# Expert up-projection: the last 24 tiles after the gate groups moved to the wide matmul form, with their semaphore counts and the PE, ACT and DVE schedules

A Trainium2 kernel in raw Bass, reviewed for correctness before it was run.

## The reference

~~~python
import math
import jax, jax.numpy as jnp
from jax import lax
import numpy as np
D_MODEL = 1024
BATCH = 1
SEQ = 256
DEPTH = 2
CHUNK = 64
Q_BLOCK = 128
HEAD_DIM = 64
FOX_HEADS = D_MODEL // (2 * HEAD_DIM)
FOX_WIDTH = FOX_HEADS * HEAD_DIM
DIFF_HEADS = D_MODEL // (4 * HEAD_DIM)
DIFF_V_DIM = 2 * HEAD_DIM
DIFF_QK_WIDTH = DIFF_HEADS * 2 * HEAD_DIM
DIFF_OUT = DIFF_HEADS * DIFF_V_DIM
SWA_Q_HEADS = D_MODEL // (2 * HEAD_DIM)
SWA_KV_HEADS = 2
SWA_GROUP = SWA_Q_HEADS // SWA_KV_HEADS
SWA_WINDOW = 128
SWA_CHUNKS = SWA_WINDOW // CHUNK
SWA_Q_WIDTH = SWA_Q_HEADS * HEAD_DIM
SWA_KV_WIDTH = SWA_KV_HEADS * HEAD_DIM
CHK_HEADS = D_MODEL // (2 * HEAD_DIM)
CHK_WIDTH = CHK_HEADS * HEAD_DIM
CHK_LEFT = 8
CHK_BAND = (CHK_LEFT + 1) * CHUNK
CHK_REL_CLIP = 256
EVEN_WIDTHS = (FOX_WIDTH, FOX_WIDTH, FOX_WIDTH, FOX_HEADS, DIFF_QK_WIDTH, DIFF_QK_WIDTH, DIFF_OUT)
EVEN_IN = 3 * FOX_WIDTH + FOX_HEADS + 2 * DIFF_QK_WIDTH + DIFF_OUT
EVEN_OUT = FOX_WIDTH + DIFF_OUT
ODD_WIDTHS = (SWA_Q_WIDTH, SWA_KV_WIDTH, SWA_KV_WIDTH, CHK_WIDTH, CHK_WIDTH, CHK_WIDTH)
ODD_IN = SWA_Q_WIDTH + 2 * SWA_KV_WIDTH + 3 * CHK_WIDTH
ODD_OUT = SWA_Q_WIDTH + CHK_WIDTH
T5_BUCKETS = 32
T5_MAX_DIST = 512
T5_HEADS = SWA_Q_HEADS
PEER_HEADS = 8
PEER_NKEYS = 128
PEER_EXPERTS = PEER_NKEYS * PEER_NKEYS
PEER_TOPK = 16
PEER_DQ = 256
PEER_TOK_BLOCK = 128
NORM_EPS = 1e-6
NEG_INF = -1e30
kernel_name = 'hybrid_chunk_causal_fox_diff_swa_chunked_peer'
def rmsnorm(x, g):
    xf = x.astype(jnp.float32)
    y = xf * lax.rsqrt(jnp.mean(xf * xf, axis=-1, keepdims=True) + NORM_EPS)
    return (y * g.astype(jnp.float32)).astype(x.dtype)
def split_cols(a, widths):
    outs, start = [], 0
    for w in widths:
        outs.append(a[..., start:start + w])
        start += w
    return outs
def t5_bucket(rel):
    nb = T5_BUCKETS // 2
    max_exact = nb // 2
    ret = jnp.where(rel > 0, nb, 0)
    n = jnp.abs(rel)
    nf = jnp.maximum(n, 1).astype(jnp.float32)
    large = max_exact + (jnp.log(nf / max_exact) / math.log(T5_MAX_DIST / max_exact)
                         * (nb - max_exact)).astype(jnp.int32)
    large = jnp.minimum(large, nb - 1)
    return ret + jnp.where(n < max_exact, n, large)
def even_mixer(h, w_in, w_out, f_bias, lam_vecs, subln_g, t5_table, layer_idx):
    b, s, _ = h.shape
    nqb = s // Q_BLOCK
    f32 = jnp.float32
    proj = jnp.einsum('bsd,de->bse', h, w_in)
    fq, fk, fv, fg, dq, dk, dv = split_cols(proj, EVEN_WIDTHS)
    fq = fq.reshape(b, s, FOX_HEADS, HEAD_DIM)
    fk = fk.reshape(b, s, FOX_HEADS, HEAD_DIM)
    fv = fv.reshape(b, s, FOX_HEADS, HEAD_DIM)
    log_f = jax.nn.log_sigmoid(fg.astype(f32) + f_bias.astype(f32))
    cum_f = jnp.cumsum(log_f, axis=1)
    cum_fk = cum_f.transpose(0, 2, 1)
    dq = dq.reshape(b, s, DIFF_HEADS, 2, HEAD_DIM)
    dk = dk.reshape(b, s, DIFF_HEADS, 2, HEAD_DIM)
    dv = dv.reshape(b, s, DIFF_HEADS, DIFF_V_DIM)
    lv = lam_vecs.astype(f32)
    lam_init = 0.8 - 0.6 * math.exp(-0.3 * layer_idx)
    lam = jnp.exp(jnp.sum(lv[0] * lv[1])) - jnp.exp(jnp.sum(lv[2] * lv[3])) + lam_init
    kpos = jnp.arange(s)
    kchunk = kpos // CHUNK
    t5_d = t5_table[:, :DIFF_HEADS].T.astype(f32)
    scale = HEAD_DIM ** -0.5
    def to_blocks(a):
        return jnp.moveaxis(a.reshape((b, nqb, Q_BLOCK) + a.shape[2:]), 1, 0)
    def block(args):
        fq_i, cf_i, dq_i, qpos = args
        sf = jnp.einsum('bqhd,bkhd->bhqk', fq_i, fk, preferred_element_type=f32) * scale
        sf = sf + cf_i.transpose(0, 2, 1)[..., None] - cum_fk[:, :, None, :]
        sf = jnp.where(kpos[None, :] <= qpos[:, None], sf, NEG_INF)
        pf = jax.nn.softmax(sf, axis=-1).astype(fv.dtype)
        of = jnp.einsum('bhqk,bkhd->bqhd', pf, fv)
        sd = jnp.einsum('bqhmd,bkhmd->bhmqk', dq_i, dk, preferred_element_type=f32) * scale
        sd = sd + t5_d[:, t5_bucket(kpos[None, :] - qpos[:, None])][None, :, None]
        sd = jnp.where(kchunk[None, :] <= (qpos // CHUNK)[:, None], sd, NEG_INF)
        pd = jax.nn.softmax(sd, axis=-1)
        pd = (pd[:, :, 0] - lam * pd[:, :, 1]).astype(dv.dtype)
        od = jnp.einsum('bhqk,bkhe->bqhe', pd, dv)
        od = rmsnorm(od, subln_g) * (1.0 - lam_init)
        return (of.reshape(b, Q_BLOCK, FOX_WIDTH), od.reshape(b, Q_BLOCK, DIFF_OUT).astype(of.dtype))
    qpos_blocks = kpos.reshape(nqb, Q_BLOCK)
    of, od = lax.map(block, (to_blocks(fq), to_blocks(cum_f), to_blocks(dq), qpos_blocks))
    of = jnp.moveaxis(of, 0, 1).reshape(b, s, FOX_WIDTH)
    od = jnp.moveaxis(od, 0, 1).reshape(b, s, DIFF_OUT)
    return jnp.einsum('bse,ed->bsd', jnp.concatenate([of, od], axis=-1), w_out)
def odd_mixer(h, w_in, w_out, sinks, rel_table, t5_table):
    b, s, _ = h.shape
    nc = s // CHUNK
    f32 = jnp.float32
    proj = jnp.einsum('bsd,de->bse', h, w_in)
    sq, sk, sv, cq, ck, cv = split_cols(proj, ODD_WIDTHS)
    scale = HEAD_DIM ** -0.5
    ci = jnp.arange(CHUNK)
    band = SWA_CHUNKS * CHUNK
    q = sq.reshape(b, nc, CHUNK, SWA_KV_HEADS, SWA_GROUP, HEAD_DIM)
    def band_gather(a):
        ap = jnp.pad(a, ((0, 0), ((SWA_CHUNKS - 1) * CHUNK, 0), (0, 0), (0, 0)))
        ap = ap.reshape(b, nc + SWA_CHUNKS - 1, CHUNK, SWA_KV_HEADS, HEAD_DIM)
        return jnp.concatenate([ap[:, j:j + nc] for j in range(SWA_CHUNKS)], axis=2)
    kb = band_gather(sk.reshape(b, s, SWA_KV_HEADS, HEAD_DIM))
    vb = band_gather(sv.reshape(b, s, SWA_KV_HEADS, HEAD_DIM))
    jpos = jnp.arange(band)
    rel = jpos[None, :] - (SWA_CHUNKS - 1) * CHUNK - ci[:, None]
    t5b = t5_table.astype(f32)[t5_bucket(rel)].transpose(2, 0, 1).reshape(SWA_KV_HEADS, SWA_GROUP, CHUNK, band)
    valid = (jnp.arange(nc)[:, None] * CHUNK - (SWA_CHUNKS - 1) * CHUNK + jpos[None, :]) >= 0
    sc = jnp.einsum('bcikgd,bcjkd->bkgcij', q, kb, preferred_element_type=f32) * scale
    sc = sc + t5b[:, :, None]
    sc = jnp.where(valid[:, None, :], sc, NEG_INF)
    sink = sinks.astype(f32).reshape(SWA_KV_HEADS, SWA_GROUP)[None, :, :, None, None, None]
    m = jnp.maximum(jnp.max(sc, axis=-1, keepdims=True), sink)
    e = jnp.exp(sc - m)
    p = e / (jnp.sum(e, axis=-1, keepdims=True) + jnp.exp(sink - m))
    oc = jnp.einsum('bkgcij,bcjkd->bcikgd', p.astype(sv.dtype), vb).reshape(b, s, SWA_Q_WIDTH)
    qd = jnp.moveaxis(cq.reshape(b, nc, CHUNK, CHK_HEADS, HEAD_DIM), 1, 0)
    pad = CHK_LEFT * CHUNK
    kp = jnp.pad(ck.reshape(b, s, CHK_HEADS, HEAD_DIM), ((0, 0), (pad, 0), (0, 0), (0, 0)))
    vp = jnp.pad(cv.reshape(b, s, CHK_HEADS, HEAD_DIM), ((0, 0), (pad, 0), (0, 0), (0, 0)))
    jb = jnp.arange(CHK_BAND)
    rel_d = pad + ci[:, None] - jb[None, :]
    bias_d = rel_table.astype(f32)[jnp.clip(rel_d, -CHK_REL_CLIP, CHK_REL_CLIP) + CHK_REL_CLIP].transpose(2, 0, 1)
    def chunk_step(args):
        q_c, c_idx = args
        k_c = lax.dynamic_slice_in_dim(kp, c_idx * CHUNK, CHK_BAND, axis=1)
        v_c = lax.dynamic_slice_in_dim(vp, c_idx * CHUNK, CHK_BAND, axis=1)
        s_c = jnp.einsum('bihd,bjhd->bhij', q_c, k_c, preferred_element_type=f32) * scale + bias_d
        s_c = jnp.where((c_idx * CHUNK - pad + jb) >= 0, s_c, NEG_INF)
        p_c = jax.nn.softmax(s_c, axis=-1).astype(v_c.dtype)
        return jnp.einsum('bhij,bjhd->bihd', p_c, v_c).reshape(b, CHUNK, CHK_WIDTH)
    od = lax.map(chunk_step, (qd, jnp.arange(nc)))
    od = jnp.moveaxis(od, 0, 1).reshape(b, s, CHK_WIDTH)
    return jnp.einsum('bse,ed->bsd', jnp.concatenate([oc, od], axis=-1), w_out)
def peer(h, w_q, sub_keys, u_tab, v_tab):
    b, s, d = h.shape
    t = b * s
    f32 = jnp.float32
    xt = h.reshape(t, d)
    q = jnp.einsum('td,de->te', xt, w_q).reshape(t, PEER_HEADS, 2, PEER_DQ // 2)
    sc = jnp.einsum('thpd,hpnd->thpn', q, sub_keys, preferred_element_type=f32)
    v1, i1 = lax.top_k(sc[:, :, 0], PEER_TOPK)
    v2, i2 = lax.top_k(sc[:, :, 1], PEER_TOPK)
    cand = (v1[..., :, None] + v2[..., None, :]).reshape(t, PEER_HEADS, PEER_TOPK * PEER_TOPK)
    cand_idx = (i1[..., :, None] * PEER_NKEYS + i2[..., None, :]).reshape(t, PEER_HEADS, PEER_TOPK * PEER_TOPK)
    top_v, top_pos = lax.top_k(cand, PEER_TOPK)
    eidx = jnp.take_along_axis(cand_idx, top_pos, axis=-1)
    gates = jax.nn.softmax(top_v, axis=-1)
    nb = t // PEER_TOK_BLOCK
    hk = PEER_HEADS * PEER_TOPK
    def blk(args):
        xb, ib, gb = args
        a = jnp.einsum('tkd,td->tk', u_tab[ib], xb, preferred_element_type=f32)
        a = jax.nn.gelu(a, approximate=False) * gb
        return jnp.einsum('tk,tkd->td', a.astype(xb.dtype), v_tab[ib])
    out = lax.map(blk, (xt.reshape(nb, PEER_TOK_BLOCK, d),
                        eidx.reshape(nb, PEER_TOK_BLOCK, hk),
                        gates.reshape(nb, PEER_TOK_BLOCK, hk)))
    return out.reshape(b, s, d)
def setup_inputs(seed: int = 0) -> dict:
    key = jax.random.key(seed)
    ks = jax.random.split(key, 24)
    n_even = (DEPTH + 1) // 2
    n_odd = DEPTH // 2
    f32 = jnp.float32
    def nrm(k, shape, sc):
        return jax.random.normal(k, shape, f32) * sc
    inv = D_MODEL ** -0.5
    return {
        'x': nrm(ks[0], (BATCH, SEQ, D_MODEL), 1.0),
        'c': nrm(ks[1], (BATCH, D_MODEL), 1.0),
        't5_bias': nrm(ks[2], (T5_BUCKETS, T5_HEADS), 0.5),
        'norm_mix': 1.0 + nrm(ks[3], (DEPTH, D_MODEL), 0.05),
        'norm_ffn': 1.0 + nrm(ks[4], (DEPTH, D_MODEL), 0.05),
        'w_mod': nrm(ks[5], (DEPTH, D_MODEL, 6 * D_MODEL), 0.5 * inv),
        'b_mod': nrm(ks[6], (DEPTH, 6 * D_MODEL), 0.02),
        'even_w_in': nrm(ks[7], (n_even, D_MODEL, EVEN_IN), inv),
        'even_w_out': nrm(ks[8], (n_even, EVEN_OUT, D_MODEL), EVEN_OUT ** -0.5),
        'fox_f_bias': 3.0 + nrm(ks[9], (n_even, FOX_HEADS), 0.5),
        'diff_lambda': nrm(ks[10], (n_even, 4, HEAD_DIM), 0.1),
        'diff_subln': 1.0 + nrm(ks[11], (n_even, DIFF_V_DIM), 0.05),
        'odd_w_in': nrm(ks[12], (n_odd, D_MODEL, ODD_IN), inv),
        'odd_w_out': nrm(ks[13], (n_odd, ODD_OUT, D_MODEL), ODD_OUT ** -0.5),
        'swa_sinks': nrm(ks[14], (n_odd, SWA_Q_HEADS), 0.5),
        'chunk_rel_bias': nrm(ks[15], (n_odd, 2 * CHK_REL_CLIP + 1, CHK_HEADS), 0.5),
        'peer_w_q': nrm(ks[16], (DEPTH, D_MODEL, PEER_HEADS * PEER_DQ), inv),
        'peer_sub_keys': nrm(ks[17], (DEPTH, PEER_HEADS, 2, PEER_NKEYS, PEER_DQ // 2), (PEER_DQ // 2) ** -0.5),
        'peer_u': nrm(ks[18], (DEPTH, PEER_EXPERTS, D_MODEL), inv),
        'peer_v': nrm(ks[19], (DEPTH, PEER_EXPERTS, D_MODEL), 0.25),
        'final_norm': 1.0 + nrm(ks[20], (D_MODEL,), 0.05),
    }
def reference(x, c, t5_bias, norm_mix, norm_ffn, w_mod, b_mod,
              even_w_in, even_w_out, fox_f_bias, diff_lambda, diff_subln,
              odd_w_in, odd_w_out, swa_sinks, chunk_rel_bias,
              peer_w_q, peer_sub_keys, peer_u, peer_v, final_norm):
    cs = jax.nn.silu(c)
    for l in range(DEPTH):
        mod = jnp.einsum('bd,de->be', cs, w_mod[l]) + b_mod[l]
        sh1, sc1, g1, sh2, sc2, g2 = jnp.split(mod, 6, axis=-1)
        h = rmsnorm(x, norm_mix[l]) * (1.0 + sc1[:, None]) + sh1[:, None]
        j = l // 2
        if l % 2 == 0:
            y = even_mixer(h, even_w_in[j], even_w_out[j], fox_f_bias[j], diff_lambda[j],
                           diff_subln[j], t5_bias, l)
        else:
            y = odd_mixer(h, odd_w_in[j], odd_w_out[j], swa_sinks[j], chunk_rel_bias[j], t5_bias)
        x = x + g1[:, None] * y
        h = rmsnorm(x, norm_ffn[l]) * (1.0 + sc2[:, None]) + sh2[:, None]
        x = x + g2[:, None] * peer(h, peer_w_q[l], peer_sub_keys[l], peer_u[l], peer_v[l])
    return rmsnorm(x, final_norm)
_drawn_inputs = setup_inputs
def setup_inputs(seed=0):
    import zlib
    import numpy as np
    out = dict(_drawn_inputs(seed))
    spreads = {}
    factors = {'norm_mix': 4.233,
     'norm_ffn': 4.187,
     'diff_lambda': 3.19,
     'diff_subln': 5.349,
     'swa_sinks': 64.0,
     'chunk_rel_bias': 3.287}
    for name, (base, spread) in spreads.items():
        noise = np.random.default_rng([zlib.crc32(name.encode()), seed]).standard_normal(out[name].shape)
        drawn = base * np.exp(spread * noise) if base else spread * noise
        out[name] = __import__('jax').numpy.asarray(drawn.astype(out[name].dtype))
    for name, factor in factors.items():
        out[name] = (out[name] * factor).astype(out[name].dtype)
    return out
~~~

## The kernel before

This version passed the check below.

Parts that the change does not touch are left out, as marked.

~~~python
import math
from contextlib import ExitStack
import numpy as np
import concourse.bass as bass
from concourse import mybir
ALU = mybir.AluOpType
ACT = mybir.ActivationFunctionType
F32 = mybir.dt.float32
F32R = mybir.dt.float32r
BF16 = mybir.dt.bfloat16
U32 = mybir.dt.uint32
AX_X = mybir.AxisListType.X
P = 128
D = 1024
KT = D // P
T = 256
TT = T // P
LAYERS = 2
HD = 64
CHUNK = 64
MAPS = 16
MAPW = 3 * P
PH = 8
TOPK = 16
NKEY = 128
NMOD = 6 * KT
NEG = -1e30
EPS = 1e-6
LAM_INIT = 0.8 - 0.6 * math.exp(-0.3 * 0)
RAWS = 4
SPLITS = 2
STAGES = 4
MODS = 3
FIRST_MODS = 11
LATE_MODS = 6
EARLY = 2 * KT
STREAM = 2 * NKEY
GROUPS = P // 4
GROUP_AT = 72
SCATTERED = T - P
EXP_AT = (16, 64)
FAR_PLACES_AT = ((0, 9), (0, 15))
SUM_AT = (24, 28)
GATE_PIECE = 4
ZERO_COLS = 512
WIDE_TILES = 56
QUERY_SPLIT = (10, 12)
QUERY_STEPS = (38, 20)
MIXED_MODS = 16
MIX_STEP = 3
WQ_RING = 4
WIDE = 4
NCAND = WIDE * TOPK + (TOPK - WIDE) * 4
HALF = D // 2
QK_TILES = (16, 13)
V_WIDTHS = ((512, 512), (512, 128))
Q_TILES = (tuple(range(0, 4)) + tuple(range(8, 12)), tuple(range(0, 4)) + tuple(range(5, 9)))
GATE_COLS = 8
FOX_AT = 9
OUT_BY = ((4, 6, 7, 8), (6, 8, 10, 12))
LATE_BY = (0, 0, 1, 4, 7, 11, 15, 19, 23, 28, 32)
C_ID, C_ONE, C_IOTA = 0, P, 2 * P
C_ROW = 3 * P
C_END = C_ROW + 1
def win_cols(l):
    return QK_TILES[l] * KT * P + sum(V_WIDTHS[l]) * KT + (GATE_COLS * KT if l == 0 else 0)
QK_AT = win_cols(0)
V_AT = QK_AT + 16 * T
BIAS_AT = (V_AT + TT * D, win_cols(1))
S_AT = 0
PT_AT = MAPS * MAPW
WOUT_AT = PT_AT + 4 * MAPW
WQ_AT = WOUT_AT + KT * D
QS_AT = QK_AT
KEYS_AT = QS_AT + 2 * 2 * T
OUT_AT = KEYS_AT
BIG = P * T
WIN_TILES = win_cols(1) // D
PIECE = D
OPEN_AT = 10
PLAIN_TILES = 2
Q_VAL, Q_IDX, Q_TOP, Q_POS, Q_REP, Q_CAND, Q_REP2 = 0, 512, 1024, 1280, 1536, 2048, 2560
Q_TMP, Q_IDF, Q_A, Q_B, Q_AF, Q_BF, Q_E, Q_G = 3072, 5120, 5632, 5888, 6144, 6400, 7168, 7424
Q_KEY = WOUT_AT
Q_HOT = WQ_AT
# ... lines 86 to 103 left out
OUT_HALVES = [(m, 0) for m in range(4)] + [(m, 1) for m in range(4)] + [(m, h) for m in range(4, KT) for h in range(2)]
# ... lines 105 to 131 left out
def build(nc, a, out):
    with ExitStack() as ctx:
        def sb(name, shape, dt=F32):
            return ctx.enter_context(nc.sbuf_tensor(name, shape, dt))
        def sem(name):
            return ctx.enter_context(nc.semaphore(name))
# ... lines 138 to 151 left out
        c_all = sb("c_all", [P, D])
        work = sb("work", [P, 4, T])
        stat = sb("stat", [P, 256])
        zero = sb("zero", [P, ZERO_COLS])
# ... lines 156 to 167 left out
        bank = [ctx.enter_context(nc.psum_tensor(f"bank{i}", [P, 512], F32)) for i in range(8)]
# ... lines 169 to 207 left out
        x_store = nc.dram_tensor("x_store", (P, KT * T), F32, kind="Internal").ap()
        s_store = nc.dram_tensor("s_store", (NKEY, P, T), F32, kind="Internal").ap()
        g_store = [nc.dram_tensor(f"g_store{l}", (NKEY * P * SCATTERED, 1), F32, kind="Internal").ap() for l in range(LAYERS)]
# ... lines 211 to 294 left out
        QK_UNITS = [QK_TILES[l] + 2 * TT + (1 if l == 0 else 0) for l in range(LAYERS)]
# ... lines 296 to 302 left out
        def _(sp):
# ... lines 304 to 317 left out
            for l in range(LAYERS):
# ... lines 319 to 322 left out
                def spill(m, r):
                    sp.wait_ge(s[l]["s_gelu"], m + 1)
                    sp.dma_start(s_store[m], work[:, r]).then_inc(s_out[r], 16)
                def fetch(j, r, round_, wait=True):
                    if wait:
                        sp.wait_ge(s[l]["al_done"], j - 3)
                    sp.wait_ge(s_out[r], 16 * (round_ + 1) + 16 * l * (NKEY // STAGES))
                    sp.dma_start(back[:, r], s_store[j]).then_inc(s_in[r], 16)
                def clear(n):
# ... lines 332 to 366 left out
                def load_gates(n, r):
                    sp.dma_start(gates[:, bass.ds(GATE_PIECE * n, GATE_PIECE), P:T],
                                 g_store[l].rearrange("(j p t) o -> p j (t o)", j=NKEY, p=P)[:, bass.ds(GATE_PIECE * n, GATE_PIECE)]).then_inc(s[l][f"far_in{r}"], 16)
                sp.wait_ge(s[l]["hot_used"], GROUPS)
                for r in range(STAGES):
                    fetch(r, r, 0, False)
# ... lines 373 to 378 left out
                for n in range(NKEY, NKEY + 8):
# ... lines 380 to 385 left out
                    if n % GATE_PIECE == 0:
                        m = (n - NKEY) // GATE_PIECE
                        load_gates(m + 1, 1 - m)
                def down_loads(j, i, r, fetches=True):
                    sp.wait_ge(s[l]["lo_done"], STREAM - 6 + 2 * j)
                    load_v(j, r)
# ... lines 392 to 417 left out
        def _(pool):
            def scatter(l):
                pool.wait_ge(s[l]["far_ready"], 2 * (l + 1))
                pool.wait_ge(zeroed, 16 * (l + 1))
                for h in range(PH):
                    if h:
                        pool.wait_ge(s[l]["far_done"], 16 * TOPK * (PH * l + h))
                    for k in range(TOPK):
                        c = h * TOPK + k
                        pool.indirect_dma_start(g_store[l], bass.IndirectOffsetOnAxis(ap=far_at[:, c:c + 1], axis=0), far_gate[:, c:c + 1], None,
                                                compute_op=ALU.add).then_inc(s[l]["far_done"], 16)
            nc.gpsimd.memset(zero[:], 0.0).then_inc(zero_ready, 1)
            for l in range(LAYERS):
# ... lines 431 to 481 left out
        def _(pe):
            def mm(o, w, x, start=True, stop=True, free=False):
                return nc.tensor.matmul(o, w, x, start=start, stop=stop, skip_group_check=free)
            def warm(b, n):
# ... lines 486 to 605 left out
            def values(l, unit):
# ... lines 607 to 611 left out
                for n, (_, col, w, _, at) in zip(unit, heads):
                    mm(bank[6 + tile % 2][at:at + w, 0:T], vv[:, 0, col:col + w], pT[:, n % 4, 0:T], True, False)
                for n, (_, col, w, _, at) in zip(unit, heads):
                    last = mm(bank[6 + tile % 2][at:at + w, P:T], vv[:, 1, col:col + w], pT[:, n % 4, T:MAPW], False, True)
                last.then_inc(s[l]["av_ps"], 1)
            def attend(l):
# ... lines 618 to 708 left out
                            last = mm(bank[u % 4][:, 0:T], wq[:, h % WQ_RING, side, k, :], hT[:, k, :], k == 0, k == KT - 1)
                        last.then_inc(s[l]["q_ps"], 1)
                    if h:
                        sub_scores(h - 1)
                sub_scores(PH - 1)
            def far_sums(l):
                pe.wait_ge(ident_ready, 1)
                pe.wait_ge(s[l]["sel_ready"], 2 * TOPK * (2 * l + 1))
                for side in range(2):
                    o = bank[6][:, side * P:(side + 1) * P]
                    for k in range(TOPK):
                        last = mm(o, ident_bf, q_hot[2 + side][:, k].rearrange("p h k -> p (h k)"), k == 0, k == TOPK - 1)
                last.then_inc(s[l]["far_ps"], 1)
            def picks(l):
                pe.wait_ge(s[l]["sel_ready"], 2 * TOPK * (2 * l + 2))
                for side in range(2):
                    for k in range(TOPK):
                        mm(bank[7][:, side * P:(side + 1) * P], q_hot[side][:, k].rearrange("p h k -> p (h k)"), ident_bf, k == 0, k == TOPK - 1)
                pe.wait_ge(s[l]["pick_ready"], l + 1)
                nc.tensor.transpose(bank[7][:, 2 * P:3 * P], q_g[:, 0].rearrange("p h k -> p (h k)"), ident).then_inc(s[l]["pick_ps"], 1)
            def experts(l):
                def wide(n, r, wait=True):
                    if wait:
                        pe.wait_ge(s[l]["s_sum"], n - 3 + WIDE_TILES * l)
                    o = bank[r][:, :]
                    for h in range(2):
                        pe.wait_ge(s[l]["hi_done"], 2 * n + h + 1)
                        pe.wait_ge(s[l]["lo_done"], 2 * n + h + 1)
                        for k in range(h * KT // 2, (h + 1) * KT // 2):
                            c = slice(k * P, (k + 1) * P)
                            mm(o, hi[:, r % 2, c], x_both[:, k].rearrange("p s t -> p (s t)"), k == 0, False)
                            last = mm(o[:, T:2 * T], lo[:, r % 2, c], x_hi[:, k, :], False, k == KT - 1)
                        last.then_inc(s[l]["w_used"], 1)
                def up(n, r, wait=True):
                    if wait:
                        pe.wait_ge(s[l]["s_gelu"], n - 1)
                    o = bank[4 + r][:, 0:T]
                    for h in range(2):
                        pe.wait_ge(s[l]["hi_done"], 2 * n + h + 1)
                        pe.wait_ge(s[l]["lo_done"], 2 * n + h + 1)
                        for k in range(h * KT // 2, (h + 1) * KT // 2):
                            c = slice(k * P, (k + 1) * P)
                            mm(o, hi[:, r, c], x_hi[:, k, :], k == 0, False)
                            mm(o, hi[:, r, c], x_lo[:, k, :], False, False)
                            last = mm(o, lo[:, r, c], x_hi[:, k, :], False, k == KT - 1)
                        last.then_inc(s[l]["w_used"], 1)
                def group(g, b, wait=True):
                    if wait:
                        pe.wait_ge(s[l]["g_copied"], g - 3)
                    pe.wait_ge(s[l]["hot_ready"], g + 1)
# ... lines 759 to 761 left out
                def down(j, r, first=False, end=False):
                    pe.wait_ge(s[l]["ah_done"], j + 1)
                    pe.wait_ge(s[l]["al_done"], j + 1)
                    for h in range(2):
# ... lines 766 to 768 left out
                        for t in range(TT):
                            o, tok = bank[2 * t + h][:, :], slice(t * P, (t + 1) * P)
                            mm(o, a_hi[:, r, tok], hi[:, r, c], first, False, True)
                            mm(o, a_hi[:, r, tok], lo[:, r, c], False, False, True)
                            last = mm(o, a_lo[:, r, tok], hi[:, r, c], False, end, True)
                        last.then_inc(s[l]["w_used"], 1)
                pe.wait_ge(s[l]["xh_done"], 2 * (l + 1))
                pe.wait_ge(s[l]["xl_done"], 2 * (l + 1))
                for r in range(4):
                    wide(r, r, False)
                with pe.Fori(1, SUM_AT[l] // 4) as i:
                    for r in range(4):
                        wide(4 * i + r, r)
                far_sums(l)
                with pe.Fori(SUM_AT[l] // 4, WIDE_TILES // 4) as i:
                    for r in range(4):
                        wide(4 * i + r, r)
                for n in range(WIDE_TILES, GROUP_AT - 2):
                    up(n, n % 2, n >= WIDE_TILES + 2)
                picks(l)
                for r in range(2):
                    up(GROUP_AT - 2 + r, r)
                pe.wait_ge(s[l]["s_sum"], WIDE_TILES * (l + 1))
                for r in range(4):
                    up(GROUP_AT + r, r % 2)
                    group(r, r, False)
                with pe.Fori(1, GROUPS // 4) as i:
                    for r in range(4):
                        up(GROUP_AT + 4 * i + r, r % 2)
                        group(4 * i + r, r)
                with pe.Fori((GROUP_AT + GROUPS) // 2, NKEY // 2) as i:
                    for r in range(2):
                        up(2 * i + r, r)
                pe.wait_ge(s[l]["g_copied"], GROUPS)
                down(0, 0, first=True)
                with pe.Fori(0, NKEY // 2 - 1) as i:
                    for r in range(2):
                        down(2 * i + 1 + r, 1 - r)
                down(NKEY - 1, 1, end=True)
            def expert_out(l):
                for m in range(KT):
                    if m % 4 == 0:
                        pe.wait_ge(s[l]["e_act"], 2 * l + 1 + m // 4)
                        pe.wait_ge(s[l]["e_dve"], 2 * l + 1 + m // 4)
                    for t in range(TT):
                        c = (m % 2) * T + t * P
                        last = nc.tensor.transpose(bank[4 + m // 2][:, c:c + P], yt[:, t, m * P:(m + 1) * P], ident)
                    if m % 2:
                        last.then_inc(s[l]["eT_ps"], 1)
            pe.wait_ge(const_in, 16)
            pe.wait_ge(silu_ready, 1)
            for k in range(KT):
                last = mm(bank[1 + k // 4][:, (k % 4) * P:(k % 4 + 1) * P], silu8[:, k:k + 1].to_broadcast([P, P]), ident)
                if k % 4 == 3:
                    last.then_inc(c_ps, 1)
            for l in range(LAYERS):
# ... lines 825 to 850 left out
        def _(act):
# ... lines 852 to 875 left out
            def norm(i, out_halves=()):
                if i == 0:
                    act.wait_ge(x_in, 16)
                for k in range(KT):
# ... lines 880 to 883 left out
                    if i or k >= 4:
                        act.wait_ge(norms["ss_ps"], KT * i + k - 3 if k >= 4 else KT * i)
                    f(work[:, k % 4, :], xT[:, k, :], ACT.Square).then_inc(norms["sq_ready"], 1)
                act.wait_ge(norms["rec_ready"], i + 1)
                f(n_root, n_rec, ACT.Sqrt).then_inc(norms["root_ready"], 1)
# ... lines 889 to 974 left out
            for l in range(LAYERS):
# ... lines 976 to 1002 left out
                    upper_y(l, n)
                for q in range(4 + 3 * (1 - l), 8):
                    split_out(l, q)
                norm(2 * l + 1, tuple(range(8, len(OUT_HALVES))))
                act.wait_ge(norms["h_ready"], KT * (2 * l + 2))
                for n in range(2):
                    c = slice(n * KT // 2, (n + 1) * KT // 2)
                    f(x_hi[:, c], hT[:, c], ACT.Copy).then_inc(s[l]["xh_done"], 1)
                for half in range(2):
                    split_out(l, query_half(3, half))
                def split(n, r, h, round_, wait=True):
                    act.wait_ge(raw_in[r], 16 * (round_ + 1) + 16 * l * (STREAM // RAWS))
                    if wait:
                        act.wait_ge(s[l]["w_used"], 2 * n + h - 3)
                    c = slice(h * HALF, (h + 1) * HALF)
                    f(hi[:, r % 2, c], raw[:, r, c], ACT.Copy).then_inc(s[l]["hi_done"], 1)
                def half_sum(n, r, round_, wait=True):
                    act.wait_ge(s[l]["w_used"], 2 * n + 2)
                    if wait:
                        act.wait_ge(s_out[r], 16 * round_ + 16 * l * (NKEY // STAGES))
                    f(work[:, r, :], bank[r][:, T:2 * T], ACT.Copy).then_inc(s[l]["s_half"], 1)
                def sum_gelu(n, r):
                    act.wait_ge(s[l]["s_sum"], n + 1 + WIDE_TILES * l)
                    f(work[:, r, :], work[:, r, :], ACT.Gelu).then_inc(s[l]["s_gelu"], 1)
                def wide_step(n, r, round_, wait=True, before=True):
                    nr, nround = (r + 2) % 4, round_ + (r + 2) // 4
                    split(n + 2, nr, 0, nround)
                    half_sum(n, r, round_, wait)
                    split(n + 2, nr, 1, nround)
                    if before:
                        sum_gelu(n - 1, (r + 3) % 4)
                def gelu(n, r, round_, wait=True):
                    act.wait_ge(s[l]["w_used"], 2 * n + 2)
                    if wait:
                        act.wait_ge(s_out[r], 16 * round_ + 16 * l * (NKEY // STAGES))
                    f(work[:, r, :], bank[4 + r % 2][:, 0:T], ACT.Gelu).then_inc(s[l]["s_gelu"], 1)
                def up_step(n, r, round_, wait=True):
                    nr, nround = (r + 2) % 4, round_ + (r + 2) // 4
                    split(n + 2, nr, 0, nround)
                    gelu(n, r, round_, wait)
                    split(n + 2, nr, 1, nround)
                def up_steps(lo, hi):
                    with act.Fori(lo // 4, hi // 4) as i:
                        for r in range(4):
                            up_step(4 * i + r, r, i)
                def copy_gates(g, b):
                    act.wait_ge(s[l]["hot_used"], g + 1)
                    dst = gates[:, :, bass.ds(4 * g, 4)]
                    f(dst, bank[b][:, :].rearrange("p (t j) -> p j t", t=4), ACT.Copy).then_inc(s[l]["g_copied"], 1)
                def split_a(j, r, b, wait=True):
                    act.wait_ge(s[l]["a_ready"], j + 1)
                    if wait:
                        act.wait_ge(s[l]["w_used"], STREAM + 2 * j - 2)
                    f(a_hi[:, r % 2, :], back[:, b, :], ACT.Copy).then_inc(s[l]["ah_done"], 1)
# ... lines 1057 to 1083 left out
                for n in range(4):
                    wide_step(n, n, 0, False, n >= 1)
                def gate_exps(w):
                    act.wait_ge(s[l]["gate_max"], 2 * l + w + 1)
                    c = q_e[:, 1 - w]
                    f(c, c, ACT.Exp).then_inc(s[l]["gate_exp"], 1)
                with act.Fori(1, EXP_AT[0] // 4) as i:
                    for r in range(4):
                        wide_step(4 * i + r, r, i)
                gate_exps(0)
                with act.Fori(EXP_AT[0] // 4, WIDE_TILES // 4) as i:
                    for r in range(4):
                        wide_step(4 * i + r, r, i)
                sum_gelu(WIDE_TILES - 1, (WIDE_TILES - 1) % 4)
                up_steps(WIDE_TILES, EXP_AT[1])
                gate_exps(1)
                up_steps(EXP_AT[1], GROUP_AT)
                act.wait_ge(s[l]["pick_copied"], l + 1)
                with act.Fori(0, GROUPS // 4) as i:
                    for r in range(4):
                        up_step(GROUP_AT + 4 * i + r, r, i + GROUP_AT // 4)
                        copy_gates(4 * i + r, r)
                up_steps(GROUP_AT + GROUPS, NKEY - 4)
                for r in range(4):
                    up_step(NKEY - 4 + r, r, NKEY // 4 - 1)
                    if r >= 2:
                        split_a(r - 2, r, r - 2, False)
                def down_step(j, r, round_):
                    nr, nround = (r + 2) % 4, round_ + (r + 2) // 4 + NKEY // 4
                    for h in range(2):
                        split(NKEY + 2 + j, nr, h, nround)
                    split_a(j + 2, r, nr)
                with act.Fori(0, NKEY // 4 - 1) as i:
                    for r in range(4):
                        down_step(4 * i + r, r, i)
                for r in range(2):
                    down_step(NKEY - 4 + r, r, NKEY // 4 - 1)
                for n in range(2):
                    act.wait_ge(s[l]["w_used"], 2 * STREAM - 1 + n)
                    f(yt[:, 0, n * 512:(n + 1) * 512], bank[n][:, :], ACT.Copy).then_inc(s[l]["e_act"], 1)
            norm(4)
        @block.vector
        def _(dve):
            steps = [0]
            def link(ins):
                steps[0] += 1
# ... lines 1130 to 1132 left out
            def root(y, m, t):
                link(v.scalar_tensor_tensor(out=t, in0=y, scalar=-0.5, in1=y, op0=ALU.mult, op1=ALU.mult))
                link(v.tensor_tensor(t, t, m, ALU.mult))
                return v.scalar_tensor_tensor(out=y, in0=t, scalar=1.5, in1=y, op0=ALU.add, op1=ALU.mult)
            def norm_root(i):
                dve.wait_ge(norms["ss_ps"], KT * (i + 1))
                link(v.tensor_scalar(n_mean, bank[7 if i % 2 else 0][:, 0:TT], 1.0 / D, EPS, ALU.mult, ALU.add))
                v.reciprocal(n_rec, n_mean).then_inc(norms["rec_ready"], 1)
                dve.wait_ge(norms["root_ready"], i + 1)
# ... lines 1142 to 1148 left out
            def modulate(l, lo, hi):
                for n in range(lo, hi):
                    r = mod_slot(n)
                    dve.wait_ge(wm_in[mod_sem(n)], 16 * mod_loads(n))
                    v.tensor_tensor_reduce(first_mods[r], first_mods[r], c_all[:], 1.0, 0.0, ALU.mult, ALU.add,
                                           mod[l][:, n:n + 1]).then_inc(s[l]["mod_tile"], 1)
            def finish_modulation(l, lo, hi, norms):
                dve.wait_ge(s[l]["mod_tile"], hi)
                link(v.tensor_tensor(mod[l][:, lo:hi], mod[l][:, lo:hi], b_mod(l)[:, lo:hi], ALU.add))
                for n in norms:
                    link(v.scalar_tensor_tensor(out=amp[l][n], in0=mod[l][:, (3 * n + 1) * KT:(3 * n + 2) * KT], scalar=1.0,
                                                in1=gain(2 * n + l), op0=ALU.add, op1=ALU.mult))
            def fox_map(h):
                dve.wait_ge(s[0]["fox_ps"], h + 2)
                for t in range(TT):
                    w = P * (t + 1)
                    c = slice(P * t, P * t + w)
                    last = v.scalar_tensor_tensor(out=fox_maps[:, h * MAPW + P * t:h * MAPW + P * t + w], in0=bank[5 + h % 3][:, 0:w],
                                                  scalar=cum_q[:, t * 8 + h:t * 8 + h + 1], in1=bias_map(0, 0)[:, c], op0=ALU.add, op1=ALU.add)
                last.then_inc(s[0]["fox_map"], 1)
            def project(l):
                if l == 0:
                    dve.wait_ge(s[0]["qk_act"], 1)
                    link(v.tensor_scalar(minz, bank[0][0:8, 0:T], f_bias, 0.0, ALU.add, ALU.min))
                    v.tensor_tensor_scan(cum, minz, softp, 0.0, ALU.add, ALU.subtract).then_inc(s[0]["cum_ready"], 1)
                    dve.wait_ge(s[0]["cum_ready"], 1)
                    v.tensor_scalar(negcum, cum, -1.0, None, ALU.mult).then_inc(s[0]["cum_ready"], 1)
# ... lines 1176 to 1230 left out
            def maximum(l, i):
                b = fox_maps[:, i * MAPW:(i + 1) * MAPW] if l == 0 and i < 8 else bias_map(l, attention_maps(l)[i][3])
                dve.wait_ge(s[l]["map_ps"], i + 1)
                for t in range(TT):
                    c = slice(P * t, P * t + P * (t + 1))
                    v.tensor_tensor_reduce(scores[:, i, c], bank[i % 4][:, c], b[:, c], 1.0, -3e38, ALU.add, ALU.max,
                                           mx[:, 2 * i + t:2 * i + t + 1]).then_inc(s[l]["map_max"], 1)
            def negate(l, g):
# ... lines 1239 to 1249 left out
            def normalise(l, g):
                dve.wait_ge(s[l]["exp_done"], g + 1)
                c = slice(8 * g, 8 * g + 8)
                if l == 1 and g < 2:
                    link(v.tensor_tensor(den[:, c], den[:, c], snk[:, c], ALU.add))
                link(v.reciprocal(rec[:, c], den[:, c]))
                if l == 0 and g >= 2:
# ... lines 1257 to 1345 left out
            def retrieve_heads(l, t, h):
# ... lines 1347 to 1351 left out
                for lo, hi, n, area in ((0, WIDE, TOPK, q_cand[:, :, 0:edge]), (WIDE, TOPK, 4, q_cand[:, :, edge:NCAND])):
                    ins = v.tensor_tensor(area.rearrange("p i (a b) -> p i a b", b=n),
                                          q_val[:, t, pair, 0, lo:hi].unsqueeze(3).to_broadcast([P, 2, hi - lo, n]),
                                          q_val[:, t, pair, 1, 0:n].unsqueeze(2).to_broadcast([P, 2, hi - lo, n]), ALU.add)
                link(ins)
                yield 500
                yield from top16([(q_cand[:, i, :], q_rep2[:, i, :], q_top[:, t, h + i, :], q_pos[:, t, h + i, :])
                                  for i in range(2)])
            def choose(l, t):
# ... lines 1361 to 1377 left out
                yield 500
                v.scalar_tensor_tensor(out=d1, in0=d1, scalar=float(WIDE - WIDE * TOPK // 4), in1=far, op0=ALU.add, op1=ALU.mult)
                link(v.tensor_tensor(d2, d2, far, ALU.mult))
                yield 500
                for n, d in ((0, d1), (1, d2)):
                    v.tensor_tensor(q_abf[n][:, t], d, ab[n], ALU.add)
                link(v.tensor_copy(q_idf[:, t], q_idx[:, t]))
                yield 600
# ... lines 1386 to 1401 left out
            def far_places(l):
                dve.wait_ge(s[l]["far_ps"], l + 1)
                link(v.tensor_scalar(far_tmp[:], bank[6][:, P:2 * P], float(P * SCATTERED), row, ALU.mult, ALU.add))
                v.scalar_tensor_tensor(out=far_at[:], in0=bank[6][:, 0:P], scalar=float(SCATTERED), in1=far_tmp[:],
                                       op0=ALU.mult, op1=ALU.add).then_inc(s[l]["far_ready"], 1)
            def experts(l):
                def lower(n, r, h):
                    dve.wait_ge(s[l]["hi_done"], 2 * n + h + 1)
                    c = slice(h * HALF, (h + 1) * HALF)
                    v.tensor_tensor(lo[:, r % 2, c], raw[:, r, c], hi[:, r % 2, c].bitcast(F32), ALU.subtract).then_inc(s[l]["lo_done"], 1)
                def one_hot(g, r, wait=True):
                    if wait:
                        dve.wait_ge(s[l]["hot_used"], g - 1)
                    v.tensor_tensor(hot[r % 2][:, 0], iota.unsqueeze(1).to_broadcast([P, 4, P]),
# ... lines 1416 to 1420 left out
                def gates_in(i, r):
                    dve.wait_ge(s[l][f"far_in{r}"], 16 * (i + 1) + 16 * l * (NKEY // GATE_PIECE // 2))
                def weigh(j, b, round_):
                    dve.wait_ge(s_in[b], 16 * (round_ + 1) + 16 * l * (NKEY // STAGES))
                    v.tensor_tensor(back[:, b, :], back[:, b, :], gates[:, bass.ds(j, 1), :].rearrange("p a t -> p (a t)"), ALU.mult)\
                        .then_inc(s[l]["a_ready"], 1)
# ... lines 1427 to 1429 left out
                def next_modulation(n, i, r, step):
                    def half(h):
                        c = slice(h * HALF, (h + 1) * HALF)
                        return v.tensor_tensor_reduce(wmod_ring[:, r, c], wmod_ring[:, r, c], c_all[:, c], 1.0, 0.0, ALU.mult, ALU.add,
                                                      tile_sum[:, 2 * r + h:2 * r + h + 1])
                    if step == 0:
# ... lines 1436 to 1439 left out
                    if step == 3:
                        dve.wait_ge(s[1]["mod_tile"], n + 1)
                        v.tensor_tensor(mod[1][:, bass.ds(n, 1)], tile_sum[:, 2 * r:2 * r + 1], tile_sum[:, 2 * r + 1:2 * r + 2], ALU.add)\
                            .then_inc(mod_kept, 1)
                def mixed_modulation(n):
                    r = n % MODS
                    dve.wait_ge(wm_in[r], 16 * (wm1_at[r] + n // MODS + 1))
                    v.tensor_tensor_reduce(wmod_ring[:, r, :], wmod_ring[:, r, :], c_all[:], 1.0, 0.0, ALU.mult, ALU.add,
                                           mod[1][:, n:n + 1]).then_inc(s[1]["mod_tile"], 1)
                def retrieval():
                    for t in (1, 0):
                        for h in range(0, PH, 2):
                            for n, took in enumerate(retrieve_heads(l, t, h)):
                                yield took
                                if (t, h, n) == (0, *FAR_PLACES_AT[l]):
                                    far_places(l)
                                    yield 400
                        yield from choose(l, t)
                left = retrieval()
                def advance(ns):
                    while ns > 0:
                        ns -= next(left, ns)
                for u in range(4, 2 + QUERY_SPLIT[l]):
                    for half in range(2):
                        lower_out(l, query_half(u, half))
                        if u >= 7:
                            advance(500)
                for n in range(QUERY_STEPS[l]):
                    advance(500)
                    if QUERY_STEPS[l] - n in (8, 4):
                        tile = 0 if QUERY_STEPS[l] - n == 8 else 1
                        for half in range(2):
                            lower(tile, tile, half)
                def sum_halves(n):
                    dve.wait_ge(s[l]["s_half"], n + 1 + WIDE_TILES * l)
                    v.tensor_tensor(work[:, n % 4, :], bank[n % 4][:, 0:T], work[:, n % 4, :], ALU.add).then_inc(s[l]["s_sum"], 1)
                for n in range(GROUP_AT - 2):
                    if 1 <= n <= WIDE_TILES:
                        sum_halves(n - 1)
                    for half in range(2):
                        lower(n + 2, (n + 2) % 4, half)
                        if l == 0 and half and n % MIX_STEP == 0 and n < MIX_STEP * MIXED_MODS:
                            mixed_modulation(n // MIX_STEP)
                        else:
                            advance(500)
                for _ in left:
                    pass
                dve.wait_ge(s[l]["pick_ps"], l + 1)
                v.tensor_copy(pick[:].rearrange("p a b -> p (a b)"), bank[7][:, 0:3 * P]).then_inc(s[l]["pick_copied"], 1)
                dve.wait_ge(s[l]["pick_copied"], l + 1)
                for g in range(4):
                    for half in range(2):
                        lower(GROUP_AT + g, g, half)
                    one_hot(g, g, g >= 2)
                with dve.Fori(1, GROUPS // 4) as i:
                    for r in range(4):
                        for half in range(2):
                            lower(GROUP_AT + 4 * i + r, r, half)
                        one_hot(4 * i + r, r)
                with dve.Fori((GROUP_AT + GROUPS) // 4, NKEY // 4) as i:
                    for r in range(4):
                        for half in range(2):
                            lower(4 * i + r, r, half)
                dve.wait_ge(s[l]["g_copied"], GROUPS)
                gates_in(0, 0)
                for n in range(2):
                    weigh(n, n, 0)
                for n in range(2):
                    for half in range(2):
                        lower(NKEY + n, n, half)
                    lower_a(n, n, n)
                def down_step(j, r, round_, mods=None):
                    weigh(j + 2, (r + 2) % 4, round_ + (r + 2) // 4)
                    for half in range(2):
                        lower(NKEY + 2 + j, (r + 2) % 4, half)
                    lower_a(j + 2, r, (r + 2) % 4)
                    if mods:
                        next_modulation(*mods)
                with dve.Fori(0, NKEY // 8 - 1) as i:
                    for r in range(8):
                        at = r // 4
                        if r % 4 == 2:
                            gates_in(i + at, 1 - at)
                        down_step(8 * i + r, r % 4, 2 * i + at, (2 * i + at + MIXED_MODS, i, at, r % 4) if l == 0 else None)
                for r in range(6):
# ... lines 1525 to 1533 left out
            dve.wait_ge(silu_e, 1)
            link(v.tensor_scalar(silu8, silu8, 1.0, None, ALU.add))
            link(v.reciprocal(silu8, silu8))
            v.tensor_tensor(silu8, c8, silu8, ALU.mult).then_inc(silu_ready, 1)
# ... lines 1538 to 1540 left out
            for l in range(LAYERS):
# ... lines 1542 to 1555 left out
                if l == 0:
                    dve.wait_ge(par_in, 16)
                    for n in range(2):
                        ins = v.tensor_tensor_reduce(stat[:, n * HD:(n + 1) * HD], lam_in[:, 2 * n, :], lam_in[:, 2 * n + 1, :], 1.0, 0.0,
                                                     ALU.mult, ALU.add, lam[:, n:n + 1])
                    ins.then_inc(lam_s, 1)
                    dve.wait_ge(lam_e, 1)
                    link(v.tensor_tensor(lam[:, 6:7], lam[:, 3:4], lam[:, 2:3], ALU.subtract))
                    v.tensor_scalar(lam[:, 7:8], lam[:, 6:7], -LAM_INIT, None, ALU.add)
                    link(v.tensor_scalar(subln_s, subln, 1.0 - LAM_INIT, None, ALU.mult))
                if l == 0:
# ... lines 1567 to 1578 left out
                for m in range(KT):
# ... lines 1580 to 1582 left out
                    v.scalar_tensor_tensor(out=xT[:, m, :], in0=bank[m % 4][:, 0:T], scalar=mod[l][:, 2 * KT + m:2 * KT + m + 1],
                                           in1=xT[:, m, :], op0=ALU.mult, op1=ALU.add).then_inc(s[l]["x_mixed"], 1)
                norm_root(2 * l + 1)
                norm_scale(2 * l + 1)
# ... lines 1587 to 1602 left out
                for m in range(KT):
                    dve.wait_ge(s[l]["eT_ps"], KT // 2 * l + m // 2 + 1)
                    c = (m % 2) * T
                    v.scalar_tensor_tensor(out=xT[:, m, :], in0=bank[4 + m // 2][:, c:c + T], scalar=mod[l][:, 5 * KT + m:5 * KT + m + 1],
                                           in1=xT[:, m, :], op0=ALU.mult, op1=ALU.add).then_inc(s[l]["x_done"], 1)
            norm_root(4)
            norm_scale(4)
# ... lines 1610 to 1623 left out
def kernel(**inputs):
    import concourse.bacc as bacc
    from concourse.bass_utils import run_bass_kernel_spmd
    i = {k: np.asarray(v) for k, v in inputs.items()}
# ... lines 1628 to 1677 left out
    args = {n[3:]: nc.dram_tensor(n, x.shape, mybir.dt.from_np(x.dtype), kind="ExternalInput").ap() for n, x in arrays.items()}
    out = nc.dram_tensor("out_yT", (D, T), F32, kind="ExternalOutput").ap()
# ... lines 1680 to 1683 left out
~~~

## The change

The up-projection tiles that follow the gate groups (104 to 127) ran three 256-column matmuls per k-step through `up`. Banks 0 to 3 are free again once the gates have been copied out, so these tiles can use `wide`: one 512-column matmul over `x_both` plus one 256-column correction. ACT then copies one half of the bank, DVE adds the other half and ACT applies Gelu in place, as for the first 56 tiles. `TAIL_AT`, `WIDE_ALL` and a `skipped` offset keep the shared `s_half` and `s_sum` counts contiguous across the gap and across layers.

~~~diff
--- before.py
+++ after.py
@@ -43,8 +43,10 @@
 SUM_AT = (24, 28)
 GATE_PIECE = 4
 ZERO_COLS = 512
 WIDE_TILES = 56
+TAIL_AT = GROUP_AT + GROUPS
+WIDE_ALL = WIDE_TILES + NKEY - TAIL_AT
 QUERY_SPLIT = (10, 12)
 QUERY_STEPS = (38, 20)
 MIXED_MODS = 16
 MIX_STEP = 3
@@ -726,11 +728,11 @@
                         mm(bank[7][:, side * P:(side + 1) * P], q_hot[side][:, k].rearrange("p h k -> p (h k)"), ident_bf, k == 0, k == TOPK - 1)
                 pe.wait_ge(s[l]["pick_ready"], l + 1)
                 nc.tensor.transpose(bank[7][:, 2 * P:3 * P], q_g[:, 0].rearrange("p h k -> p (h k)"), ident).then_inc(s[l]["pick_ps"], 1)
             def experts(l):
-                def wide(n, r, wait=True):
+                def wide(n, r, wait=True, skipped=0):
                     if wait:
-                        pe.wait_ge(s[l]["s_sum"], n - 3 + WIDE_TILES * l)
+                        pe.wait_ge(s[l]["s_sum"], n - skipped - 3 + WIDE_ALL * l)
                     o = bank[r][:, :]
                     for h in range(2):
                         pe.wait_ge(s[l]["hi_done"], 2 * n + h + 1)
                         pe.wait_ge(s[l]["lo_done"], 2 * n + h + 1)
@@ -787,20 +789,23 @@
                     up(n, n % 2, n >= WIDE_TILES + 2)
                 picks(l)
                 for r in range(2):
                     up(GROUP_AT - 2 + r, r)
-                pe.wait_ge(s[l]["s_sum"], WIDE_TILES * (l + 1))
+                pe.wait_ge(s[l]["s_sum"], WIDE_TILES + WIDE_ALL * l)
                 for r in range(4):
                     up(GROUP_AT + r, r % 2)
                     group(r, r, False)
                 with pe.Fori(1, GROUPS // 4) as i:
                     for r in range(4):
                         up(GROUP_AT + 4 * i + r, r % 2)
                         group(4 * i + r, r)
-                with pe.Fori((GROUP_AT + GROUPS) // 2, NKEY // 2) as i:
-                    for r in range(2):
-                        up(2 * i + r, r)
                 pe.wait_ge(s[l]["g_copied"], GROUPS)
+                for r in range(4):
+                    wide(TAIL_AT + r, r, False)
+                with pe.Fori(TAIL_AT // 4 + 1, NKEY // 4) as i:
+                    for r in range(4):
+                        wide(4 * i + r, r, True, TAIL_AT - WIDE_TILES)
+                pe.wait_ge(s[l]["s_sum"], WIDE_ALL * (l + 1))
                 down(0, 0, first=True)
                 with pe.Fori(0, NKEY // 2 - 1) as i:
                     for r in range(2):
                         down(2 * i + 1 + r, 1 - r)
@@ -1020,18 +1025,18 @@
                     act.wait_ge(s[l]["w_used"], 2 * n + 2)
                     if wait:
                         act.wait_ge(s_out[r], 16 * round_ + 16 * l * (NKEY // STAGES))
                     f(work[:, r, :], bank[r][:, T:2 * T], ACT.Copy).then_inc(s[l]["s_half"], 1)
-                def sum_gelu(n, r):
-                    act.wait_ge(s[l]["s_sum"], n + 1 + WIDE_TILES * l)
+                def sum_gelu(n, r, skipped=0):
+                    act.wait_ge(s[l]["s_sum"], n - skipped + 1 + WIDE_ALL * l)
                     f(work[:, r, :], work[:, r, :], ACT.Gelu).then_inc(s[l]["s_gelu"], 1)
-                def wide_step(n, r, round_, wait=True, before=True):
+                def wide_step(n, r, round_, wait=True, before=True, skipped=0):
                     nr, nround = (r + 2) % 4, round_ + (r + 2) // 4
                     split(n + 2, nr, 0, nround)
                     half_sum(n, r, round_, wait)
                     split(n + 2, nr, 1, nround)
                     if before:
-                        sum_gelu(n - 1, (r + 3) % 4)
+                        sum_gelu(n - 1, (r + 3) % 4, skipped)
                 def gelu(n, r, round_, wait=True):
                     act.wait_ge(s[l]["w_used"], 2 * n + 2)
                     if wait:
                         act.wait_ge(s_out[r], 16 * round_ + 16 * l * (NKEY // STAGES))
@@ -1102,11 +1107,17 @@
                 with act.Fori(0, GROUPS // 4) as i:
                     for r in range(4):
                         up_step(GROUP_AT + 4 * i + r, r, i + GROUP_AT // 4)
                         copy_gates(4 * i + r, r)
-                up_steps(GROUP_AT + GROUPS, NKEY - 4)
                 for r in range(4):
-                    up_step(NKEY - 4 + r, r, NKEY // 4 - 1)
+                    wide_step(TAIL_AT + r, r, TAIL_AT // 4, True, r >= 1, TAIL_AT - WIDE_TILES)
+                with act.Fori(TAIL_AT // 4 + 1, NKEY // 4 - 1) as i:
+                    for r in range(4):
+                        wide_step(4 * i + r, r, i, True, True, TAIL_AT - WIDE_TILES)
+                for r in range(4):
+                    wide_step(NKEY - 4 + r, r, NKEY // 4 - 1, True, True, TAIL_AT - WIDE_TILES)
+                    if r == 3:
+                        sum_gelu(NKEY - 1, 3, TAIL_AT - WIDE_TILES)
                     if r >= 2:
                         split_a(r - 2, r, r - 2, False)
                 def down_step(j, r, round_):
                     nr, nround = (r + 2) % 4, round_ + (r + 2) // 4 + NKEY // 4
@@ -1469,14 +1480,14 @@
                     if QUERY_STEPS[l] - n in (8, 4):
                         tile = 0 if QUERY_STEPS[l] - n == 8 else 1
                         for half in range(2):
                             lower(tile, tile, half)
-                def sum_halves(n):
-                    dve.wait_ge(s[l]["s_half"], n + 1 + WIDE_TILES * l)
-                    v.tensor_tensor(work[:, n % 4, :], bank[n % 4][:, 0:T], work[:, n % 4, :], ALU.add).then_inc(s[l]["s_sum"], 1)
+                def sum_halves(n, r, skipped=0):
+                    dve.wait_ge(s[l]["s_half"], n - skipped + 1 + WIDE_ALL * l)
+                    v.tensor_tensor(work[:, r, :], bank[r][:, 0:T], work[:, r, :], ALU.add).then_inc(s[l]["s_sum"], 1)
                 for n in range(GROUP_AT - 2):
                     if 1 <= n <= WIDE_TILES:
-                        sum_halves(n - 1)
+                        sum_halves(n - 1, (n - 1) % 4)
                     for half in range(2):
                         lower(n + 2, (n + 2) % 4, half)
                         if l == 0 and half and n % MIX_STEP == 0 and n < MIX_STEP * MIXED_MODS:
                             mixed_modulation(n // MIX_STEP)
@@ -1495,12 +1506,20 @@
                     for r in range(4):
                         for half in range(2):
                             lower(GROUP_AT + 4 * i + r, r, half)
                         one_hot(4 * i + r, r)
-                with dve.Fori((GROUP_AT + GROUPS) // 4, NKEY // 4) as i:
+                for r in range(4):
+                    for half in range(2):
+                        lower(TAIL_AT + r, r, half)
+                    if r >= 2:
+                        sum_halves(TAIL_AT + r - 2, r - 2, TAIL_AT - WIDE_TILES)
+                with dve.Fori(TAIL_AT // 4 + 1, NKEY // 4) as i:
                     for r in range(4):
                         for half in range(2):
                             lower(4 * i + r, r, half)
+                        sum_halves(4 * i + r - 2, (r + 2) % 4, TAIL_AT - WIDE_TILES)
+                for r in (2, 3):
+                    sum_halves(NKEY - 4 + r, r, TAIL_AT - WIDE_TILES)
                 dve.wait_ge(s[l]["g_copied"], GROUPS)
                 gates_in(0, 0)
                 for n in range(2):
                     weigh(n, n, 0)
~~~

## The check

The check is the build for the chip, then a run in the instruction-level simulator with its race detector on. The run must end, and the outputs must be finite and agree with the reference within bounds. The ways it can end:

A. it passes
B. a data race: two accesses to the same memory (SBUF, PSUM or DRAM) that nothing orders, a PSUM bank conflict among them
C. a semaphore race: a wait that different increments can meet, or an increment or clear that is not ordered with a wait and can change what the wait sees
D. deadlock or hang: instructions wait on each other for ever, whether the build finds the cycle, the simulator stops, or the run times out
E. NaN or inf turns up in an output or on the way
F. wrong values: finite, but they differ from the reference by more than the check allows
G. a read of memory that was never written or still holds another tile's data, or an access out of bounds
H. the build refuses the kernel: no space, an operand or instruction that the hardware rules do not allow, or a check of the builder such as low-precision accumulation
I. the chip stops the program with an error

## The review, before the run

Constants: `TAIL_AT` = 72 + 32 = 104, `WIDE_ALL` = 56 + 24 = 80, and `skipped` = 48.

**Counts.**
- DVE calls `sum_halves` for 0..55. In the tail it covers 104 and 105 in the peeled trip, 106..125 in the loop (i = 27..31), then 126 and 127. That is 80 per layer.
- ACT calls `half_sum` for 0..55 and 104..127, also 80.
- `sum_gelu` covers 104..126 through `before`, plus the explicit 127. Tile 103 is rightly skipped by `r >= 1`, because `gelu` already did it.
- The layer offset `WIDE_ALL * l` matches these totals. `w_used` still rises by two per tile.

**PSUM banks 0–3.** PE waits `g_copied` ≥ 32 before the first tail `wide`, so the group data has been read. From tile 108 it waits `s_sum` ≥ n - 51, which is 57 for n = 108, meaning tile 104 has been summed. ACT's read of columns T:2T precedes DVE's read of 0:T through `s_half`. `down` starts only after `s_sum` ≥ 80(l+1). No bank conflict is found.

**`work` ring.** `half_sum` at round 26 waits `s_out[r]` ≥ 416 + 512l, so the spill of tile 100+r is complete. The DVE add and the in-place Gelu are ordered by `s_half` and `s_sum`. Safe.

**hi/lo rings.** `wide` indexes `r % 2` and r equals n % 4, the same slot that `split` and `lower` use. `split` still waits `w_used` ≥ 2n+h-3. Safe.

**Numerics.** The same three products are summed in a different grouping. `x_both` was live until tile 127 before the change as well. No shape or dtype is new.

**Steady-state order.** At step n ACT runs `split(n+2, 0)`, `half_sum(n)`, `split(n+2, 1)`, `sum_gelu(n-1)`. DVE runs `lower(n+2)` and then `sum_halves(n)`. `sum_gelu(n-1)` needs only `sum_halves(n-1)`, which sits behind `lower(n+1)`, fed by the previous ACT step. There is no cycle inside the loop.

**The seam into the down-projection, the place to trust least.** ACT's last four steps still interleave `split_a`:

- r = 2: `wide_step(126)`, then `split_a(0, 2, 0, False)`, which opens with `act.wait_ge(s[l]["a_ready"], j + 1)`, that is `a_ready` ≥ 1.
- r = 3: `wide_step(127)`, which contains `half_sum(127)`.

The shown increment of `a_ready` is DVE's `weigh`. DVE now runs `for r in (2, 3): sum_halves(NKEY - 4 + r, r, ...)` before the `g_copied` wait, `gates_in(0, 0)` and `weigh(0, 0, 0)`.

`sum_halves(127)` waits `s_half` ≥ 127 - 48 + 1 = 80 in layer 0. When ACT reaches `split_a(0)` it has issued 56 + 23 = 79 increments. The 80th is `half_sum(127)`, which stands behind `split_a(0)` in ACT's own stream.

So ACT waits for `a_ready` = 1, which needs DVE to get past `sum_halves(127)`. DVE waits for `s_half` = 80, which needs ACT to get past `split_a(0)`. Both streams execute in order, and no other engine is shown to raise either semaphore. `a_ready` carries no layer offset in its wait, so it starts at 0 in layer 0.

PE then stalls at `s_sum` ≥ 80, having reached 79. SP is left without the Gelu of tile 127.

The old code had no such edge. DVE reached `weigh(0)` right after `lower(127)`, which needs only the split made in ACT's step 125. Moving both `split_a` calls after step 127, or `weigh(0)` before `sum_halves(127)`, would open the cycle.

This is a cycle in hand-placed waits across engine streams, so the program should build and then stop in the simulator during layer 0. Every access before that point is ordered, so no race or wrong value should be reported earlier.

Chances: A 2, B 1, C 1, D 94, E 0, F 1, G 0, H 1, I 0.

Forecast: D

## The result

The version deadlocked.

~~~text
DeadlockException: Deadlock detected!
simulate(): machine quiescent with 7 timeline(s) still parked — deadlock:
  core 0 I-12722: parked on SemWait { wait: SyncWait { sync_type: semaphore, id: 203, ant_name: Some("s_half"), wait_mode: sem_ge_imm, wait_value: Some(80), wait_reg: None }, receive_overhead_ns: 7 }
  core 0 I-12725: parked on DeviceAcquire { device: Engine { engine: DVE, component: WAIT_STAGE }, role: OTHER, parts: DeviceParts { mask: 65535, mode: 0 } }
  core 0 I-1998: parked on SemWait { wait: SyncWait { sync_type: semaphore, id: 175, ant_name: Some("a_ready_0"), wait_mode: sem_ge_imm, wait_value: Some(4), wait_reg: None }, receive_overhead_ns: 8 }
  core 0 I-5025: parked on SemWait { wait: SyncWait { sync_type: semaphore, id: 204, ant_name: Some("s_sum"), wait_mode: sem_ge_imm, wait_value: Some(80), wait_reg: None }, receive_overhead_ns: 12 }
  core 0 I-566: parked on SemWait { wait: SyncWait { sync_type: semaphore, id: 177, ant_name: Some("al_done_0"), wait_mode: sem_ge_imm, wait_value: Some(1), wait_reg: None }, receive_overhead_ns: 0 }
  core 0 I-9287: parked on SemWait { wait: SyncWait { sync_type: semaphore, id: 175, ant_name: Some("a_ready_0"), wait_mode: sem_ge_imm, wait_value: Some(1), wait_reg: None }, receive_overhead_ns: 8 }
  core 0 I-9289: parked on DeviceAcquire { device: Engine { engine: Activation, component: WAIT_STAGE }, role: OTHER, parts: DeviceParts { mask: 65535, mode: 0 } }
  Core 0: DVE waits for ACT, ACT waits for DVE.
  The program has branches, so an instruction said to be still to come may never run.
  Core 0: DVE is stuck at I-12722 (TensorTensor, kernel.py:1486): s_half (Sem203) is 79 and must be >= 80. ACT I-9293 (Activation, kernel.py:1028) would add 1, but comes 4 instructions after I-9287, where ACT is stuck; 24 more instructions would add to it.
  Core 0: ACT is stuck at I-9287 (Activation, kernel.py:1061): a_ready_0 (Sem175) is 0 and must be >= 1. DVE I-12726 (TensorTensor, kernel.py:1436) would add 1, but comes 2 instructions after I-12722, where DVE is stuck; 15 more instructions would add to it.
  Core 0: SP is stuck at I-566 (EventSemaphore, just before kernel.py:332): al_done_0 (Sem177) is 0 and must be >= 1. DVE I-12734 (TensorTensor, kernel.py:1440) would add 1, but comes 6 instructions after I-12722, where DVE is stuck; 15 more instructions would add to it.
  Core 0: PL is stuck at I-1998 (DMACopy, kernel.py:456): a_ready_0 (Sem175) is 0 and must be >= 4. DVE I-12726 (TensorTensor, kernel.py:1436) would add 1, but comes 2 instructions after I-12722, where DVE is stuck; 15 more instructions would add to it.
[cut]
~~~

## The repair

A later version passed the same check. Against the failing version:

~~~diff
--- before.py
+++ after.py
@@ -1511,24 +1511,23 @@
                     for half in range(2):
                         lower(TAIL_AT + r, r, half)
                     if r >= 2:
                         sum_halves(TAIL_AT + r - 2, r - 2, TAIL_AT - WIDE_TILES)
                 with dve.Fori(TAIL_AT // 4 + 1, NKEY // 4) as i:
                     for r in range(4):
                         for half in range(2):
                             lower(4 * i + r, r, half)
                         sum_halves(4 * i + r - 2, (r + 2) % 4, TAIL_AT - WIDE_TILES)
-                for r in (2, 3):
-                    sum_halves(NKEY - 4 + r, r, TAIL_AT - WIDE_TILES)
                 dve.wait_ge(s[l]["g_copied"], GROUPS)
                 gates_in(0, 0)
                 for n in range(2):
                     weigh(n, n, 0)
+                    sum_halves(NKEY - 2 + n, n + 2, TAIL_AT - WIDE_TILES)
                 for n in range(2):
                     for half in range(2):
                         lower(NKEY + n, n, half)
                     lower_a(n, n, n)
                 def down_step(j, r, round_, mods=None):
                     weigh(j + 2, (r + 2) % 4, round_ + (r + 2) // 4)
                     for half in range(2):
                         lower(NKEY + 2 + j, (r + 2) % 4, half)
                     lower_a(j + 2, r, (r + 2) % 4)
~~~

## Which parts matter

Each of these was run through the same check:

- only the part of the repair at lines 1520 to 1521 (from `for r in (2, 3):`) of the failing version: deadlocked, as before
- only the part of the repair at lines 1526 to 1526 (from `for n in range(2):`) of the failing version: deadlocked, as before

## Why

**The lines.** On DVE the tail ends with two sums placed ahead of the first gate product:

`for r in (2, 3):` / `sum_halves(NKEY - 4 + r, r, TAIL_AT - WIDE_TILES)`

The `g_copied` wait, `gates_in(0, 0)` and `weigh(n, n, 0)` come after them. On ACT the last four steps kept `if r >= 2: split_a(r - 2, r, r - 2, False)`. So `split_a(0)` stands between `wide_step` of tile 126 and `wide_step` of tile 127.

**Code order.**
- ACT: `half_sum(126)`, the Gelu of tile 125, `split_a(0)`, then, inside step 127, `half_sum(127)`.
- DVE: `sum_halves(126)`, `sum_halves(127)`, then `weigh(0)`.

**The arithmetic.** In layer 0, `sum_halves(127)` waits `n - skipped + 1 + WIDE_ALL * l` = 127 - 48 + 1 = 80 on `s_half`. Before `split_a(0)`, ACT has issued 56 increments for tiles 0 to 55 and 23 for tiles 104 to 126, which is 79. The tool prints "s_half (Sem203) is 79 and must be >= 80" and says that ACT I-9293 would add 1 "but comes 4 instructions after I-9287, where ACT is stuck".

I-9287 waits `a_ready_0` ≥ 1, which is the `j + 1` of `split_a(0)`. Its first increment is `weigh(0)`, DVE I-12726, which stands behind I-12722. Each engine therefore waits for an instruction that the other holds behind its own stalled wait.

The other stops follow from this. PE is parked on `s_sum` ≥ 80, the wait before `down`, and only 79 sums were made by the count above. SP is at `al_done_0` ≥ 1, which is `j - 3` in `fetch` for j = 4. The Pool queue waits `a_ready_0` ≥ 4.

**The cause in the change.** The old ACT tail used `gelu`, which waits on PE's `w_used` and the spill's `s_out[r]` but on no DVE sum, and DVE had no sums there. DVE could then reach `weigh(0)` without ACT's step 127. The wide form gave DVE a new dependence on `half_sum`, and the new sums were put ahead of `weigh`.

**The repair.** It deletes the two-trip loop and puts `sum_halves(NKEY - 2 + n, n + 2, ...)` after each `weigh(n, n, 0)`. DVE's order becomes `weigh(0)`, sum of 126, `weigh(1)`, sum of 127. `split_a(0)` is released, ACT reaches `half_sum(127)`, and `sum_gelu(126)` (`s_sum` ≥ 79) needs the sum of 126, which no later ACT instruction holds back. The explicit Gelu of 127 then follows the sum of 127, and `split_a(1)` finds `weigh(1)` done. This removes the cycle itself and silences nothing.

**The parts.** Both halves of the repair are needed.
- With only the insertion, the old loop still stands before `weigh`, so the same cycle remains.
- With only the deletion, `s_sum` reaches 78 by count, while `sum_gelu(126)` needs 79 and PE needs 80. The run deadlocked, but the place where it stopped is not printed.

By the counts, only the sum of 127 had to move. Tile 126 needs `s_half` ≥ 79, which ACT gives before `split_a(0)`. Moving 127 alone was not run.

The counter offsets, `skipped` and the PE tail are not part of the cycle. The ACT tail supplies one half of it, `split_a(0)` ahead of `half_sum(127)`. All of these are unchanged in the version that passed, which moved only the DVE side.

**Not settled.** The left-out lines hide where SP spills tiles 126 and 127, and what the Pool DMA at line 456 does.

## On a chip

The program would hang on a chip as well, because the cycle lies in the emitted waits. The Trainium skill's "PSUM — Partial Sum Buffer" states that the ScalarE and VectorE queues are strict FIFO, so neither engine can run past its stalled wait, and its "Debugging Trainium Hangs" lists unsatisfiable semaphore waits as a cause of hangs. No chip run is shown.

## The review in hindsight

The review named the fault and the right letter. The deciding step was to write ACT's last steps out in order and count `s_half` at the moment ACT enters `split_a(0)`: "it has issued 56 + 23 = 79 increments. The 80th is `half_sum(127)`, which stands behind `split_a(0)`". The tool printed the same 79 and 80.

It also did not stop at the loop, where it found no cycle. It went on to the seam, where peeled steps interleave work of the next phase.

Its second proposed cure, `weigh(0)` before `sum_halves(127)`, is the order that the passing version has. Its first, both `split_a` calls after step 127, was not run.

One detail was looser than the dump. "SP is left without the Gelu of tile 127" is true by count, but SP was parked earlier, at the `al_done` wait of `fetch`, which depends on the same stalled `weigh`. This did not affect the forecast.

## What to carry to other kernels

When a stage gains a new hand-off between two engines, write out both engines' instruction orders through the drain and into the next phase, not only the steady loop. At each peeled step that already starts the next phase, count the semaphore value reached there and compare it with what the other engine waits for before it serves that phase. Counter totals can balance exactly, as they did here, while the order still forms a cycle. A repair that moves an instruction must both take it out of the old place and put it in the new one: each half alone still deadlocked.
